# A change to a kernel

A Trainium2 kernel in raw Bass. Each change is traced through the code before it is run; then its result is given, and at the end why.

## The inputs

From the reference program:

~~~python
D_MODEL = 1024
BATCH = 1
SEQ = 1024
DEPTH = 1
DEC_BATCH = 8
DEC_SEQ = 4
PAST_LEN = 8192
PAGE_SIZE = 128
N_BRANCH = 4
BRANCH_W = D_MODEL // 2
CONV_A_W = 3
A_GROUPS = 8
RET_HEADS = 4
RET_DK = BRANCH_W // RET_HEADS
RET_DV = BRANCH_W // RET_HEADS
ROPE_BASE = 10000.0
CONV_C_W = 31
C_GROUPS = 8
ML_HEADS = 4
ML_DK = BRANCH_W // ML_HEADS
CHUNK = 128
EPS = 1e-6
N_IN = 16 * BRANCH_W + 2 * ML_HEADS + N_BRANCH * D_MODEL
kernel_name = "hybrid_gated_parallel_conv_retnet_conformer_mlstm_step"
_drawn_inputs = setup_inputs
def setup_inputs(seed: int = 0) -> dict:
    key = jax.random.key(seed)
    ks = jax.random.split(key, 24)
    W = BRANCH_W
    f32 = jnp.float32
    def nrm(k, shape, s):
        return jax.random.normal(k, shape, f32) * s
    return {
        "x_prompt": nrm(ks[0], (BATCH, SEQ, D_MODEL), 1.0),
        "x_sample": nrm(ks[1], (DEC_BATCH, DEC_SEQ, D_MODEL), 1.0),
        "state_conv_a": nrm(ks[2], (DEPTH, DEC_BATCH, CONV_A_W - 1, W), 1.0),
        "state_ret": nrm(ks[3], (DEPTH, DEC_BATCH, RET_HEADS, RET_DK, RET_DV), 0.1),
        "state_conv_c": nrm(ks[4], (DEPTH, DEC_BATCH, CONV_C_W - 1, W), 1.0),
        "state_mlstm_C": nrm(ks[5], (DEPTH, DEC_BATCH, ML_HEADS, ML_DK, ML_DK), 0.1),
        "state_mlstm_n": nrm(ks[6], (DEPTH, DEC_BATCH, ML_HEADS, ML_DK), 0.1),
        "state_mlstm_m": nrm(ks[7], (DEPTH, DEC_BATCH, ML_HEADS), 1.0),
        "norm_g": 1.0 + nrm(ks[8], (DEPTH, D_MODEL), 0.05),
        "w_in": nrm(ks[9], (DEPTH, D_MODEL, N_IN), D_MODEL ** -0.5),
        "conv_a_w": nrm(ks[10], (DEPTH, CONV_A_W, W), CONV_A_W ** -0.5),
        "conv_c_w": nrm(ks[11], (DEPTH, CONV_C_W, W), CONV_C_W ** -0.5),
        "conv_c_b": nrm(ks[12], (DEPTH, W), 0.02),
        "ln_c_g": 1.0 + nrm(ks[13], (DEPTH, W), 0.05),
        "ln_c_b": nrm(ks[14], (DEPTH, W), 0.02),
        "ret_gn_g": 1.0 + nrm(ks[15], (DEPTH, W), 0.05),
        "ml_gn_g": 1.0 + nrm(ks[16], (DEPTH, W), 0.05),
        "ml_gate_b": jnp.concatenate([nrm(ks[17], (DEPTH, ML_HEADS), 0.1),
                                      jnp.linspace(3.0, 6.0, ML_HEADS, dtype=f32)[None, :]
                                      + nrm(ks[18], (DEPTH, ML_HEADS), 0.1)], axis=-1),
        "w_br": nrm(ks[19], (DEPTH, N_BRANCH, W, D_MODEL), W ** -0.5),
        "w_out": nrm(ks[20], (DEPTH, D_MODEL, D_MODEL), D_MODEL ** -0.5),
        "final_g": 1.0 + nrm(ks[21], (D_MODEL,), 0.05),
    }
def setup_inputs(seed=0):
    import zlib
    import numpy as np
    out = dict(_drawn_inputs(seed))
    spreads = {}
    factors = {'conv_c_b': 8.0, 'ln_c_g': 5.531, 'ln_c_b': 32.543, 'ret_gn_g': 4.073, 'ml_gn_g': 3.991}
    for name, (base, spread) in spreads.items():
        noise = np.random.default_rng([zlib.crc32(name.encode()), seed]).standard_normal(out[name].shape)
        drawn = base * np.exp(spread * noise) if base else spread * noise
        out[name] = __import__('jax').numpy.asarray(drawn.astype(out[name].dtype))
    for name, factor in factors.items():
        out[name] = (out[name] * factor).astype(out[name].dtype)
    return out
~~~

## The kernel

This version passes the check below. Parts that the changes do not touch are left out, as marked.

~~~python
from contextlib import ExitStack
import concourse.bass as bass
from concourse import mybir
F32 = mybir.dt.float32
F32R = mybir.dt.float32r
ALU = mybir.AluOpType
ACT = mybir.ActivationFunctionType
P = 128
D = 1024
KD = D // P
TP, NB, TS = 1024, 8, 4
NS = NB * TS
T = TP + NS
BLK = T // 3
W = 512
HEADS = 4
CH = TP // P
EPS = 1e-6
KSCALE = float(P) ** -0.5
# ... lines 20 to 23 left out
BANKS = 6
KP = 3
V_CW, V_AW, V_CB, V_LG, V_LB, V_RG, V_MG = 0, 31, 34, 35, 36, 37, 38
NV = 39
C_ID = 0
# ... lines 29 to 32 left out
def make_plan():
# ... lines 34 to 39 left out
    def phase(group, tasks):
        first, at = len(units), 0
        for g in group:
            unit(*g)
        blocks = [(u, b) for u in range(first, len(units)) for b in range(3)]
        if not first:
            blocks[:6] = [(u, b) for b in range(3) for u in range(2)]
        for u, b in blocks:
            for half in range(2):
                plan.append(("blk", u, b, half))
                if b == 2 and half:
                    plan.append(("next",))
                plan.extend(tasks.pop(at, ()))
                at += 1
        for more in sorted(tasks):
            plan.extend(tasks[more])
    def spread(steps, start, stride):
        out = {}
        for i, s in enumerate(steps):
            out.setdefault(int(start + i * stride), []).extend(s)
        return out
    def attention(hd):
        t = [[("a", hd, 0)]]
        t += [[("b", hd, c - 1), ("a", hd, c)] for c in range(1, CH)]
        t += [[("b", hd, CH - 1), ("as", hd)], [("bs1", hd), ("pn", hd)], [("bs2", hd)],
              [("pr", hd)], [], [("pt", hd, 0)], [("pt", hd, 1)]]
        return t
    def cols(base, h):
        return ("wa", (base + h * P) // P)
    def mlstm(h):
        return [("mq", cols(5632, h), h), ("mk", cols(6144, h), h), ("mv", cols(6656, h), h), ("mo", cols(7168, h), h)]
    def ret(h):
        return [("rq", cols(2048, h), h + 4), ("rk", cols(2560, h), h + 4), ("rv", cols(3072, h), h + 4)]
    def z(hd):
        return [("z", cols(7680, hd) if hd < 4 else cols(3584, hd - 4), hd)]
    def glu(g):
        return [("cv", cols(4096, g), g), ("cg", cols(4608, g), g)]
    def branch_a(g):
        return [("ac", cols(512, g), g), ("au", cols(1024, g), g), ("ab", cols(0, g), g), ("az", cols(1536, g), g)]
    def project(n, order):
        group = []
# ... lines 81 to 96 stand in the diff
    phase(late(ret(0), z(3)) + p[:1], spread(attention(3), 0, 1.9))
    phase(p[1:], {})
    for h in range(1, 4):
        steps = attention(h + 3)
        tasks = spread(steps[:6], 0, 2)
        tasks.update(spread(steps[6:], 12, 1.3))
        phase(late(ret(h), z(h + 3)), tasks)
    p = project(1, 1)
    phase(late(glu(0), z(7)) + p[:1], spread(attention(7), 0, 1.5))
# ... lines 106 to 124 left out
    extra = []
# ... lines 126 to 146 left out
    for o in order:
        if isinstance(o, int):
            where[o] = len(full)
            full.append(splits[o])
        else:
            full.append((("wo", o[1]), ("keep", o[1])))
    for r in range(RING):
        full.append((("wo", 6 + r), ("last", r)))
    full.append((("wo", 5), ("keep", 5)))
    units = [(k, i, where[s]) for k, i, s in units]
    return units, full, plan
# ... lines 158 to 165 stand in the diff
    n, out = {"A": 0, "V": 0}, []
    for kind, _, _ in UNITS:
        for _ in range(3):
            e = FREES[kind]
            n[e] += 1
            out.append((e, n[e]))
    return out
FREED = freed_counts()
def running(kinds):
    n, out = 0, {}
    for u, (kind, _, _) in enumerate(UNITS):
# ... lines 177 to 187 left out
def hybrid_step(nc, xT, xtok, ngain, wa, wg, wi, wb, wo, vec, fg, gbias, c1, c2, decay, rot, ah, chist, m0, st,
                y, sa_p, sa_s, sc_p, sc_s, o_p, o_s, om_p, om_s):
    ctx = ExitStack()
    with ctx:
        base = -(-nc.sbuf_base // 32) * 32
        spot = [base]
        def at(name, shape, dt, offset):
            return nc.alloc_sbuf_tensor_at(name, shape, dt, offset=offset)
# ... lines 196 to 202 left out
        def sem(name):
            return ctx.enter_context(nc.semaphore(name))
        h_hi = sb("h_hi", [P, KD, T], F32R)
        h_lo = sb("h_lo", [P, KD, T], F32R)
        acc_at = spot[0]
# ... lines 208 to 210 left out
        o_lo = sb("o_lo", [P, HEADS, T], F32R)
        w_hi = [sb(f"w_hi{i}", [P, D], F32R) for i in range(RING)]
        w_lo = [sb(f"w_lo{i}", [P, D], F32R) for i in range(RING)]
        stage = [sb(f"stage{i}", [P, D]) for i in range(RING)]
        cst = sb("cst", [P, C1])
        vc = sb("vc", [P, HEADS, NV])
        eps = sb("eps", [P, 1])
        ng = sb("ng", [P, KD])
# ... lines 219 to 226 stand in the diff
        buf_at = [x_at, x_at + 12 * T]
        zs_at = spot[0]
        zs = sb("zs", [P, T])
        tab_at = spot[0]
        tab = sb("tab", [P, T])
        smp = sb("smp", [P, NB, P + 1])
        rt_at = spot[0]
        rt = sb("rt", [P, CH + 1, P + 1])
        sg_at = spot[0]
        sg = [sb(f"sg{i}", [P, BLK]) for i in range(2)]
        small_at = spot[0]
        rb = at("rb", [P, BLK], F32, sg_at)
        v1s = at("v1s", [P, P + 1], F32, o_at + 12 * T)
        kx = at("kx", [P, NB, P], F32, o_at + 28 * T)
# ... lines 241 to 249 left out
        mv = sb("mv", [P, CH + 1, 2])
# ... lines 251 to 260 left out
        cst2 = sb("cst2", [P, C2])
        assert spot[0] <= o_at
        gif = at("gif", [8, T], F32, zs_at)
# ... lines 264 to 285 left out
        gb = sb("gb", [8, 1])
# ... lines 287 to 314 left out
        bank = [ctx.enter_context(nc.psum_tensor(f"bank{i}", [P, 512], F32)) for i in range(BANKS)]
        tb = ctx.enter_context(nc.psum_tensor("tb", [P, 512], F32))
        pb = ctx.enter_context(nc.psum_tensor("pb", [P, 512], F32))
        ident = cst[:, C_ID:C_ID + P]
        nm_row = nc.dram_tensor("nm_row", [CH * HEADS, P], F32, kind="Internal").ap()
        xt_in = [sem(f"xt_in{i}") for i in range(6)]
        const_in = sem("const_in")
        w_in = [sem(f"w_in{i}") for i in range(RING)]
        hi_done = sem("hi_done")
        lo_done = sem("lo_done")
# ... lines 325 to 338 stand in the diff
        hl_pool = sem("hl_pool")
        act_step = sem("act_step")
        dve_step = sem("dve_step")
# ... lines 342 to 358 left out
        qkv_dve = sem("qkv_dve")
# ... lines 360 to 369 left out
        smp_in = sem("smp_in")
# ... lines 371 to 386 left out
        late_in = sem("late_in")
# ... lines 388 to 400 left out
        def tok(b):
            return slice(b * BLK, (b + 1) * BLK)
# ... lines 403 to 426 left out
        def walk(handlers):
            for step in PLAN:
                if step[0] in handlers:
                    handlers[step[0]](*step[1:])
# ... lines 431 to 445 left out
            def wait(self):
                self.eng.wait_ge(self.s, self.n)
        @block.sync
        def _(sp):
# ... lines 450 to 474 stand in the diff
            for i in range(9):
                r0 = i * P if i < 8 else T - P
                if i >= 2:
                    sp.wait_ge(y_sum, 2 * (i - 1))
                sp.dma_start(xr[i % 2][:, :], xtok[r0:r0 + P, :]).then_inc(xr_in[i % 2], 16)
        @block.tensor
        def _(pe):
# ... lines 482 to 517 stand in the diff
                    pe.wait_ge(olo_done, 4 * info[0] + 4)
                if n >= BANKS:
                    e, c = FREED[n - BANKS]
                    pe.wait_ge(freed[e], c)
                blk_half(u, b, 0)
            def blk_half(u, b, half):
                kind = UNITS[u][0]
                n, nk = place(u, b), (4 if kind == "p" else KD)
                a_hi, a_lo = (o_hi, o_lo) if kind == "p" else (h_hi, h_lo)
                for k in range(nk // 2 * half, nk // 2 * (half + 1)):
# ... lines 528 to 532 left out
                    mm = pe.matmul(out, lo, a_hi[:, k, tok(b)], start=False, stop=(k == nk - 1))
                if half:
                    mm.then_inc(blk_done, 1)
            def m1():
                pe.wait_ge(gate_act, 1)
                for c in range(CH + 1):
                    r = P if c < CH else NS
                    mm = pe.transpose(tb[0:r, 8 * c:8 * c + 8], gif[0:8, seg(c)], ident[0:8, 0:8])
                mm.then_inc(gate_pe, 1)
            def m3():
# ... lines 543 to 546 left out
            def m4():
# ... lines 548 to 551 left out
                pe.transpose(pb[0:4, 288:320], ff[0:NS, 32:36], ident[0:NS, 0:NS]).then_inc(gate_pe, 1)
            def m5():
                pe.wait_ge(gate_dve, 5)
                pe.matmul(tb[0:1, 0:32], cm[1][:, P - 1:P], ident[0:32, 0:32], start=True, stop=True)
                pe.matmul(tb[0:1, 32:64], ft[:, P - 1:P], ident[0:32, 0:32], start=True, stop=True).then_inc(gate_pe, 1)
            def m6():
# ... lines 558 to 561 left out
                for h in range(HEADS):
                    mm = pe.matmul(tb[:, 192 + 8 * h:200 + 8 * h], ident[0:4, h:h + 1].to_broadcast([4, P]), dms[:, :],
                                   start=True, stop=True)
                mm.then_inc(gate_pe, 1)
            def m7():
                pe.wait_ge(gate_dve, 7)
                pe.transpose(pb[:, 0:32], nm[:, :], ident[0:32, 0:32])
                for i in range(3):
                    mm = pe.transpose(pb[0:NS, 32 + 4 * i:36 + 4 * i], rs[:, i, :], ident[0:4, 0:4])
                mm.then_inc(gate_pe, 1)
            def mws():
                pe.wait_ge(gate_dve, 8)
                for h in range(HEADS):
                    mm = pe.matmul(pb[0:NS, h * NS:(h + 1) * NS], ident[0:4, h:h + 1].to_broadcast([4, NS]), rs[:, 0, :],
# ... lines 576 to 598 left out
            def b(hd, c):
                q, _, _, _ = tiles(hd)
# ... lines 601 to 616 left out
            def bs1(hd):
# ... lines 618 to 621 left out
                pe.wait_ge(smp_in, 16 * (hd + 1))
# ... lines 623 to 627 left out
            def state_half(hd, half):
                e = width(hd)
                for i in range(4):
                    out = tb[:, 129 * i:129 * i + e] if i < 3 else pb[:, 258:258 + e]
                    mm = pe.matmul(out, kx[:, 4 * half + i, :], v1s[:, 0:e], start=True, stop=True)
                mm.then_inc(upd_ready, 1)
            def bs2(hd):
                pe.wait_ge(upd_done, 2 * hd + 1)
                state_half(hd, 1)
            def pt(hd, half):
                pe.wait_ge(norm_done, hd + 1)
                if half == 0:
                    pe.wait_ge(upd_done, 2 * hd + 2)
                    for g, t in ((0, tb), (1, pb)):
                        for c in range(4):
                            mm = pe.transpose(t[:, c * P:(c + 1) * P], rt[:, 4 * g + c, 0:P], ident)
                        mm.then_inc(pt_ready, 1)
                else:
                    pe.wait_ge(pt_used, 3 * hd + 1)
                    pe.transpose(tb[:, 0:NS], rt[0:NS, CH, 0:P], ident[0:NS, 0:NS]).then_inc(pt_ready, 1)
            def ln1(b):
                pe.wait_ge(pt_used, 24)
                pe.wait_ge(ln_dve, 4 * b + 1)
                pe.matmul(tb[:, 0:BLK], ones[:, :], lnsq[:, 0, :], start=True, stop=True).then_inc(ln_pe, 1)
# ... lines 652 to 658 stand in the diff
            for i in range(9):
                s = seg(i) if i < 8 else slice(T - P, T)
                pe.wait_ge(fin_lo, i + 3)
                if i < 3:
                    for n in range(3 * NU - BANKS, 3 * NU):
                        if n % BANKS // 2 == i:
                            pe.wait_ge(freed[FREED[n][0]], FREED[n][1])
                if i >= 4:
                    pe.wait_ge(y_sum, 2 * (i - 3))
                for q in range(4):
                    out = ring[2 * (i % 4) + q // 2][:, 256 * (q % 2):256 * (q % 2) + 256]
                    for k in range(KD):
# ... lines 671 to 680 left out
                        mm = pe.matmul(out, h_lo[:, k, s], hi, start=False, stop=(k == KD - 1))
                    if q % 2:
                        mm.then_inc(y_pe, 1)
        @block.scalar
        def _(act):
            own = Chain(act, act_step)
            nxt = [0]
            def split_hi(n):
# ... lines 689 to 691 left out
                if dst[0] == "ring" and dst[1] >= RING:
                    act.wait_ge(blk_done, place(dst[1] - RING, 2) + 1)
                if dst[0] == "last":
                    act.wait_ge(blk_done, place(NU + dst[1] - RING, 2) + 1)
# ... lines 696 to 701 left out
                    act.wait_ge(acc_final, 1)
                act.activation(dst_of(dst, size)[0], stage[n % RING][:, 0:size], ACT.Copy).then_inc(hi_done, 1)
            def next_():
# ... lines 705 to 749 stand in the diff
                    act.wait_ge(sg_used, n - 1)
                act.activation(sg[n % 2][:, :], src, ACT.Sigmoid).then_inc(sg_ready, 1)
            def blk(u, b):
# ... lines 753 to 766 stand in the diff
                    if kind in ("mo", "rv") and b == 2:
                        act.wait_ge(freed["A"], FREED[n][1])
                        act.sem_inc(qkv_act, 1)
                elif kind in ("z", "az", "cz"):
                    if kind == "z" and b == 0 and 3 <= info[0] < 7:
                        act.wait_ge(qkv_dve, info[0] + 2)
                    sigmoid_to_sg(u, b, ps)
                elif kind in ("cv", "ac"):
# ... lines 775 to 777 left out
                    act.activation(cb[:, tok(b)], ps, ACT.Copy).then_inc(freed["A"], 1)
                elif kind == "cg":
                    sigmoid_to_sg(u, b, ps)
                    act.wait_ge(sg_ready, SGN[(u, b)] + 1)
                    act.sem_inc(freed["A"], 1)
                elif kind == "g":
                    m = GN[(u, b)]
                    if m >= 3:
                        act.wait_ge(gs_used, m - 2)
                    if info[1] == 0 and info[0] >= 2:
# ... lines 788 to 794 stand in the diff
                own(act.activation(ef[:, :], lf[:, :], ACT.Exp, scale=-1.0))
                own.wait()
                act.activation(ef[:, :], ef[:, :], ACT.Ln, bias=1.0).then_inc(gate_act, 1)
            def m7():
# ... lines 799 to 801 left out
            def mw(c):
                act.wait_ge(gate_dve, 9 + c)
                act.activation(wt[:, c, :, :], wt[:, c, :, :], ACT.Exp).then_inc(gate_act, 1)
            def mws():
                act.wait_ge(gate_dve, 17)
                act.activation(wts[:, :, :], wts[:, :, :], ACT.Exp).then_inc(gate_act, 1)
            def a(hd, c):
                _, ws, _ = head(hd)
# ... lines 810 to 829 left out
            def b(hd, c):
                inter, _, _ = head(hd)
# ... lines 832 to 835 left out
                if c:
                    act.activation(t1[0:r, 0:e], pb[0:r, P + 1:P + 1 + e], ACT.Copy, scale=inter(c)[0:r]).then_inc(t1_ready, 1)
# ... lines 838 to 841 left out
            def bs1(hd):
                inter, _, _ = head(hd)
# ... lines 844 to 847 left out
            def pr(hd):
                act.wait_ge(var_done, hd + 1)
                act.activation(rstd[:, :], mv[:, :, 1], ACT.Sqrt, bias=eps[:, :]).then_inc(sd_done, 1)
            def split_out(n, src, k):
                act.wait_ge(gated, n + 1)
                act.activation(o_hi[:, k, :], src[:, :], ACT.Copy).then_inc(ohi_done, 1)
            def pt(hd, half):
                if half:
                    split_out(hd, zs, hd % 4)
            def tap0(g):
# ... lines 858 to 863 left out
                for src, dst in zip(taps_of(ext[g % 2], 0, CW), halves(cc[g])):
                    act.activation(dst, src, ACT.Identity, scale=vc[:, g, V_CW:V_CW + 1],
                                   bias=vc[:, g, V_CB:V_CB + 1]).then_inc(tap0_done, 1)
# ... lines 867 to 872 left out
            def ln2(b):
                act.wait_ge(ln_pe, 2 * b + 2)
                act.activation(lnr[:, :], pb[:, 0:BLK], ACT.Sqrt, bias=eps[:, :]).then_inc(ln_act, 1)
            def ln3(g):
                act.wait_ge(ln_dve, 12 + g)
                act.activation(sl[:, :], cc[g][:, :], ACT.Sigmoid, scale=vc[:, g, V_LG:V_LG + 1],
                               bias=vc[:, g, V_LB:V_LB + 1]).then_inc(ln_act, 1)
            def blk_and_out(u, b, half):
                if not half:
                    return
                blk(u, b)
                kind, info, _ = UNITS[u]
                if b == 2 and kind in ("az", "cz"):
                    g = info[0]
                    split_out((8 if kind == "az" else 12) + g, ta if kind == "az" else cc[g], g)
            def fin_first(part):
                act.wait_ge(blk_done, place(LASTG, 2) + 1)
                act.wait_ge(acc_done, 21 + part)
# ... lines 891 to 897 stand in the diff
                next_()
            act.wait_ge(acc_final, 1)
            def fin(i):
                s = seg(i)
                act.activation(h_hi[:, :, s], acc[:, :, s], ACT.Copy).then_inc(fin_hi, 1)
            for i in range(9):
                if i + 2 < 9:
                    fin(i + 2)
# ... lines 906 to 908 left out
                act.activation(squares[:, :], yt[i % 2][:, :], ACT.Square, accum_out=ss[:, i, 0:1]).then_inc(y_sq, 1)
                act.wait_ge(y_sq, i + 1)
                act.activation(ss[:, i, 1:2], ss[:, i, 0:1], ACT.Sqrt, scale=1.0 / D, bias=eps[:, :]).then_inc(y_act, 1)
# ... lines 912 to 917 left out
        def _(pool):
            nxt = [0]
            def split_lo(n):
# ... lines 921 to 924 left out
                pool.tensor_tensor(lo, stage[n % RING][:, 0:size], hi.bitcast(F32), ALU.subtract).then_inc(lo_done, 1)
            def next_():
                if nxt[0] < NSPL:
                    split_lo(nxt[0])
# ... lines 929 to 951 stand in the diff
                pool.wait_ge(cn_final, 2 * hd + 2)
                pool.dma_start(o_p[hd], cn[hd % 2][:, :]).then_inc(cn_out[hd % 2], 16)
                if hd < 7:
                    pool.wait_ge(smp_out, 16 * (hd + 1))
                    pool.dma_start(smp[:, :, :], st[hd + 1]).then_inc(smp_in, 16)
            def split_out(n, src, k):
                pool.wait_ge(ohi_done, n + 1)
                pool.tensor_tensor(o_lo[:, k, :], src[:, :], o_hi[:, k, :].bitcast(F32), ALU.subtract).then_inc(olo_done, 1)
            def pr(hd):
# ... lines 961 to 964 left out
            def pt(hd, half):
                if half:
                    split_out(hd, zs, hd % 4)
            def blk(u, b, half):
                if not half:
                    return
                kind, info, _ = UNITS[u]
# ... lines 972 to 999 left out
            def m7():
# ... lines 1001 to 1003 left out
            def m6():
                pool.wait_ge(gate_dve, 7)
                pool.dma_start(nm_row[:, :], nm[:, :]).then_inc(nm_out, 16)
# ... lines 1007 to 1013 stand in the diff
            for i in range(2):
                pool.wait_ge(cn_out[i], 16 * 4)
                pool.wait_ge(ext_out[i], 64)
            pool.wait_ge(misc_out, 16 * 4)
        @block.vector
# ... lines 1019 to 1061 stand in the diff
            own(dve.memset(ex[:, :, :], 0.0))
            own(dve.memset(ff[:, :], 0.0))
            own(dve.memset(aa[:, :], 0.0))
# ... lines 1065 to 1068 left out
            def rotate(ps, dst, b, n):
# ... lines 1070 to 1074 left out
                TT(rb[hw:P, :], ps[hw:P, :], c, ALU.mult).then_inc(freed["V"], 1)
                own.wait()
                own(TT(dst[0:hw, :], dst[0:hw, :], rb[0:hw, :], ALU.subtract))
                dve.wait_ge(freed["V"], FREED[n][1])
                own(TT(dst[hw:P, :], dst[hw:P, :], rb[hw:P, :], ALU.add))
                own.wait()
            def blk(u, b, half):
                if not half:
                    return
                kind, info, _ = UNITS[u]
# ... lines 1085 to 1091 stand in the diff
                    dve.wait_ge(blk_done, n + 1)
                    if kind == "mk":
                        free(dve.tensor_scalar(qkv[hd % 2][:, 1, tok(b)], ps, KSCALE, None, ALU.mult))
                    else:
                        free(dve.tensor_copy(qkv[hd % 2][:, 2, tok(b)], ps))
                        if b == 2:
                            dve.wait_ge(freed["V"], FREED[n][1])
                            dve.sem_inc(qkv_dve, 1)
                elif kind in ("rq", "rk"):
                    hd = info[0]
                    dve.wait_ge(blk_done, n + 1)
                    dve.wait_ge(tab_in, 16)
                    rotate(ps, qkv[hd % 2][:, 0 if kind == "rq" else 1, tok(b)], b, n)
                    if kind == "rk" and b == 2:
                        dve.sem_inc(qkv_dve, 1)
                elif kind == "z":
# ... lines 1108 to 1111 left out
                    TT(zs[:, tok(b)], ps, sg[m % 2][:, :], ALU.mult).then_inc(sg_used, 1)
                    dve.wait_ge(sg_used, m + 1)
                    dve.sem_inc(freed["V"], 1)
                elif kind == "cg":
                    g, m = info[0], SGN[(u, b)]
                    dve.wait_ge(sg_ready, m + 1)
                    dve.wait_ge(freed["A"], FREED[n - 3][1])
# ... lines 1119 to 1130 left out
                elif kind == "au":
                    g = info[0]
                    dve.wait_ge(blk_done, n + 1)
                    dve.wait_ge(freed["A"], FREED[n - 3][1])
# ... lines 1135 to 1144 left out
                    dve.sem_inc(freed["V"], 1)
# ... lines 1146 to 1171 left out
                    dve.sem_inc(freed["V"], 1)
# ... lines 1173 to 1184 left out
                        dve.sem_inc(freed["V"], 1)
# ... lines 1186 to 1189 left out
                        dve.sem_inc(freed["V"], 1)
# ... lines 1191 to 1194 left out
            def m1():
# ... lines 1196 to 1204 left out
            def m2():
# ... lines 1206 to 1213 left out
            def m3():
# ... lines 1215 to 1221 left out
            def m4():
# ... lines 1223 to 1254 left out
            def m5():
# ... lines 1256 to 1265 left out
            def m6():
# ... lines 1267 to 1274 left out
            def m7():
# ... lines 1276 to 1290 left out
            def mw(c):
# ... lines 1292 to 1300 left out
            def mws():
# ... lines 1302 to 1372 left out
            def bs2(hd):
# ... lines 1374 to 1397 left out
            def pr(hd):
# ... lines 1399 to 1407 left out
            def pt(hd, half):
                gain = vc[:, hd % 4, (V_MG if hd < 4 else V_RG):(V_MG if hd < 4 else V_RG) + 1]
# ... lines 1410 to 1456 left out
            def ln3(g):
# ... lines 1458 to 1461 left out
                own(TT(cc[g][:, :], cc[g][:, :], sl[:, :], ALU.mult))
# ... lines 1463 to 1465 left out
                a(hd, CH)
            def fin_first(part):
                for i in range(2):
# ... lines 1469 to 1475 stand in the diff
            dve.sem_inc(acc_final, 1)
            def fin(i):
                s = seg(i)
                dve.wait_ge(fin_hi, i + 3)
                TT(h_lo[:, :, s], acc[:, :, s], h_hi[:, :, s].bitcast(F32), ALU.subtract).then_inc(fin_lo, 1)
            dve.wait_ge(late_in, 32)
            for i in range(9):
# ... lines 1483 to 1487 left out
                for q in range(2):
                    dve.wait_ge(y_pe, 2 * i + q + 1)
                    s = slice(512 * q, 512 * q + 512)
                    TT(yt[i % 2][:, s], (bank + [tb, pb])[2 * (i % 4) + q][:, :], xr[i % 2][:, s], ALU.add).then_inc(y_sum, 1)
                dve.wait_ge(y_act, i + 1)
                dve.reciprocal(ss[:, i, 1:2], ss[:, i, 1:2]).then_inc(y_rec, 1)
# ... lines 1494 to 1496 left out
                dve.scalar_tensor_tensor(yo[i % 2][:, :], yt[i % 2][:, :], ss[:, i, 1:2], fgb[:, :], ALU.mult,
                                         ALU.mult).then_inc(y_done, 1)
def _constants(np):
# ... lines 1500 to 1515 left out
    c2 = np.zeros((P, C2), f)
# ... lines 1517 to 1588 left out
~~~

## The check

Each version is built for the chip and then run in the instruction-level simulator with its race detector on. The run must end, and the outputs must be finite and agree with the reference within bounds. A version can fail by a data race, a semaphore race, a deadlock, NaN or inf, wrong values, a read of memory that it has not written, or a refusal by the build. The simulator fills memory that was never written with NaN and refuses most reads of bytes that still belong to an earlier tile.

## Change 1, to the kernel above

~~~diff
--- before.py
+++ after.py
@@ -81,16 +81,28 @@
         for j in range(KD):
             group += [("g", ("wg", n * KD + j), order, j), ("p", ("wb", n * KD + j), order, j)]
         return group
-    gates = {10: [("m1",)], 11: [("m2",)], 14: [("m3",)], 15: [("m4",)], 19: [("m5",)], 22: [("m6",)], 24: [("m7",)]}
+    gates = {16: [("m1",)], 17: [("m2",)], 20: [("m3",)], 22: [("m4",)], 25: [("m5",)], 28: [("m6",)], 30: [("m7",)]}
     for c in range(0, CH, 2):
-        gates[28 + c // 2] = [("mw", c), ("mw", c + 1)]
-    gates[32] = [("mws",)]
-    phase([("if", ("wi", 0))] + mlstm(0)[:2] + z(0) + mlstm(0)[2:], gates)
+        gates[33 + c // 2] = [("mw", c), ("mw", c + 1)]
+    gates[37] = [("mws",)]
+    for b in range(3):
+        gates.setdefault(19 + 2 * b, []).append(("renorm", b))
+    gates[3] = [("scale", 0)]
+    gates[4] = [("recip", 1)]
+    gates[7] = [("spread", 0), ("scale", 1)]
+    gates[8] = [("recip", 2)]
+    gates[9] = [("sumsq", 1)]
+    gates[11] = [("scale", 2)]
+    gates[12] = [("spread", 1)]
+    gates[13] = [("sumsq", 2)]
+    gates[15] = [("spread", 2)]
+    raw = [(k + "0", s, 0) for k, s, _ in mlstm(0)[:3]]
+    phase([("if", ("wi", 0))] + raw + z(0) + mlstm(0)[3:], gates)
     def late(group, late_unit):
         return group[:2] + late_unit + group[2:]
     for h in range(1, 4):
         if h == 1:
-            phase(mlstm(1), spread(attention(0), 1, 1.55))
+            phase(mlstm(1), spread(attention(0), 3, 1.45))
         else:
             phase(late(mlstm(h), z(h - 1)), spread(attention(h - 1), 0, 2.05))
     p = project(3, 0)
@@ -158,8 +170,11 @@
 UNITS, SPLITS, PLAN = make_plan()
 NU, NSPL = len(UNITS), len(SPLITS)
 LASTG = max(u for u in range(NU) if UNITS[u][0] == "g")
-FREES = {k: "A" for k in ("mq", "mo", "if", "rv", "cv", "cg", "ac", "g")}
-FREES |= {k: "V" for k in ("mk", "mv", "rq", "rk", "z", "au", "ab", "az", "cz", "p")}
+FREES = {k: "A" for k in ("mq", "mo", "rv", "cv", "cg", "ac", "g")}
+FREES |= {k: "V" for k in ("if", "mq0", "mk0", "mv0", "mk", "mv", "rq", "rk", "z", "au", "ab", "az", "cz", "p")}
+RAW = 4
+ROWS = [list(range(3 * g, 3 * g + 3)) for g in range(3)]
+XQ = 5
 def place(u, b):
     return 2 * b + u if u < 2 else 3 * u + b
 def freed_counts():
@@ -219,8 +234,8 @@
         ss = sb("ss", [P, 9, 2])
         x_at = spot[0]
         xt = at("xt", [P, 3, KD, BLK], F32, o_at)
-        sq = [at(f"sq{i}", [P, KD, BLK], F32, acc_at + 4 * KD * BLK * i) for i in range(2)]
-        rstd_b = at("rstd_b", [P, T], F32, acc_at + 8 * KD * BLK)
+        xq = [at(f"xq{i}", [P, D], F32, acc_at + 4 * D * i) for i in range(XQ)]
+        rstd_b = at("rstd_b", [P, T], F32, acc_at + 4 * D * XQ)
         ones = sb("ones", [P, P])
         x_at = spot[0]
         qkv = [sb(f"qkv{i}", [P, 3, T]) for i in range(2)]
@@ -325,14 +340,16 @@
         blk_done = sem("blk_done")
         freed = {"A": sem("freed_by_act"), "V": sem("freed_by_dve")}
         ones_set = sem("ones_set")
+        raw_hi = sem("raw_hi")
+        raw_lo = sem("raw_lo")
+        xq_in = [sem(f"xq_in{i}") for i in range(XQ)]
         sq_done = sem("sq_done")
-        ss_done = sem("ss_done")
         sqrt_done = sem("sqrt_done")
-        hg_act = sem("hg_act")
-        half_sum = sem("half_sum")
-        hn_pool = sem("hn_pool")
+        recip_done = sem("recip_done")
+        spread_done = sem("spread_done")
+        spread_used = sem("spread_used")
         hn_dve = sem("hn_dve")
-        recip_done = sem("recip_done")
+        gif_done = sem("gif_done")
         ng_in = sem("ng_in")
         hh_done = sem("hh_done")
         hl_dve = sem("hl_dve")
@@ -450,25 +467,36 @@
             def tile(n):
                 ap = src_of(SPLITS[n][0])
                 sp.dma_start(stage[n % RING][:, 0:ap.shape[-1]], ap).then_inc(w_in[n % RING], 16)
-            for i in range(6):
+            def feature_rows(i):
                 b, k0 = i // 2, 4 * (i % 2)
                 sp.dma_start(xt[:, b, k0:k0 + 4, :], xT[b, :, k0:k0 + 4, :]).then_inc(xt_in[i], 16)
-                if i == 1:
-                    sp.dma_start(ng[:, :], ngain).then_inc(ng_in, 16)
-                    tile(0)
-                if i == 3:
-                    tile(1)
+            def token_rows(i):
+                r = P if i < CH else NS
+                if i >= XQ:
+                    sp.wait_ge(sq_done, i - XQ + 1)
+                sp.dma_start(xq[i % XQ][0:r, :], xtok[i * P:i * P + r, :]).then_inc(xq_in[i % XQ], 16)
+            sp.dma_start(ng[:, :], ngain).then_inc(ng_in, 16)
+            tile(0)
+            feature_rows(0)
+            feature_rows(1)
+            tile(1)
+            feature_rows(2)
+            feature_rows(3)
             sp.dma_start(cst[:, :], c1).then_inc(const_in, 16)
             sp.dma_start(vc[:, :, :], vec).then_inc(const_in, 16)
             sp.dma_start(m0t[:, :], m0).then_inc(const_in, 16)
             sp.dma_start(gb[:, :], gbias).then_inc(const_in, 16)
+            for i in range(3):
+                token_rows(i)
+            feature_rows(4)
+            feature_rows(5)
+            sp.dma_start(cst2[:, :], c2).then_inc(late_in, 16)
             for n in range(2, NSPL):
                 sp.wait_ge(lo_done, n - RING + 1)
                 tile(n)
                 if n == 2:
-                    sp.wait_ge(hn_dve, 3)
-                    sp.wait_ge(hn_pool, 3)
-                    sp.dma_start(cst2[:, :], c2).then_inc(late_in, 16)
+                    for i in range(3, 9):
+                        token_rows(i)
             sp.wait_ge(blk_done, 3 * NU)
             sp.wait_ge(olo_done, 16)
             sp.dma_start(fgb[:, :], fg.partition_broadcast(P)).then_inc(late_in, 16)
@@ -482,36 +510,34 @@
             def keep_busy(n):
                 for _ in range(n):
                     pe.matmul(bank[4][:, 0:P], ones[:, :], ones[:, :], start=True, stop=True)
-            def mean(b):
-                if b == 0:
-                    for i in range(2):
-                        keep_busy((12, 5)[i])
-                        pe.wait_ge(half_sum, i + 1)
-                        mm = pe.matmul(tb[:, 0:BLK], ones[:, :], sq[0][:, 4 * i, :], start=(i == 0), stop=(i == 1))
-                    mm.then_inc(ss_done, 1)
-                    return
-                for k in range(KD):
-                    if k % 4 == 0:
-                        pe.wait_ge(sq_done, 2 * b + k // 4 + 1)
-                    mm = pe.matmul((pb if b == 1 else bank[5])[:, 0:BLK], ones[:, :],
-                                   sq[b % 2][:, k, :], start=(k == 0), stop=(k == KD - 1))
-                mm.then_inc(ss_done, 1)
+            def spread(g):
+                pe.wait_ge(recip_done, g + 1)
+                if g == 0:
+                    pe.wait_ge(const_in, 64)
+                if g == 2:
+                    pe.wait_ge(spread_used, 1)
+                for j, i in enumerate(ROWS[g]):
+                    r = P if i < CH else NS
+                    mm = pe.matmul((tb, pb, tb)[g][:, j * P:j * P + r], ss[0:r, i, 1:2].to_broadcast([r, P]), ident[0:r, 0:r],
+                                   start=True, stop=True)
+                mm.then_inc(spread_done, 1)
             pe.wait_ge(ones_set, 1)
-            mean(0)
-            keep_busy(12)
-            mean(1)
-            keep_busy(14)
+            keep_busy(15)
             def blk(u, b, half):
                 kind, info, s = UNITS[u]
                 n = place(u, b)
                 if half:
+                    if u == 0:
+                        pe.wait_ge(raw_lo, 8 * b + 8)
                     blk_half(u, b, 1)
                     if n == 0:
-                        mean(2)
+                        keep_busy(5)
                     return
                 if b == 0:
                     pe.wait_ge(lo_done, s + 1)
                 if u == 0:
+                    pe.wait_ge(raw_lo, 8 * b + 4)
+                if u == RAW:
                     pe.wait_ge(hl_dve, b + 1)
                     pe.wait_ge(hl_pool, b + 1)
                 if kind == "p" and b == 0 and info[1] == 0:
@@ -652,7 +678,7 @@
             def ln2(b):
                 pe.wait_ge(ln_dve, 4 * b + 3)
                 pe.matmul(pb[:, 0:BLK], ones[:, :], lnsq[:, 0, :], start=True, stop=True).then_inc(ln_pe, 1)
-            walk({"blk": blk, "m1": m1, "m3": m3, "m4": m4, "m5": m5, "m6": m6, "m7": m7, "mws": mws,
+            walk({"blk": blk, "spread": spread, "m1": m1, "m3": m3, "m4": m4, "m5": m5, "m6": m6, "m7": m7, "mws": mws,
                   "a": a, "b": b, "as": as_, "bs1": bs1, "bs2": bs2, "pt": pt, "ln1": ln1, "ln2": ln2})
             ring = bank + [tb, pb]
             pe.wait_ge(lo_done, NSPL - 3)
@@ -705,45 +731,37 @@
                 if nxt[0] < NSPL:
                     split_hi(nxt[0])
                     nxt[0] += 1
-            def square(i):
+            def raw(i):
                 b, k0 = i // 2, 4 * (i % 2)
                 act.wait_ge(xt_in[i], 16)
-                if b == 2:
-                    act.wait_ge(ss_done, 1)
-                act.activation(sq[b % 2][:, k0:k0 + 4, :], xt[:, b, k0:k0 + 4, :], ACT.Square).then_inc(sq_done, 1)
-            def root(b):
-                act.wait_ge(ss_done, b + 1)
-                act.activation(rstd_b[:, tok(b)], (tb, pb, bank[5])[b][:, 0:BLK], ACT.Sqrt, scale=0.5,
+                for k in range(k0, k0 + 4):
+                    act.activation(h_hi[:, k, tok(b)], xt[:, b, k, :], ACT.Copy, scale=ng[:, k:k + 1]).then_inc(raw_hi, 1)
+            def sumsq(g):
+                for i in ROWS[g]:
+                    r = P if i < CH else NS
+                    act.wait_ge(xq_in[i % XQ], 16 * (i // XQ + 1))
+                    act.activation(xq[i % XQ][0:r, :], xq[i % XQ][0:r, :], ACT.Square, accum_out=ss[0:r, i, 0:1]).then_inc(sq_done, 1)
+                act.wait_ge(sq_done, 3 * g + 3)
+                act.activation(ss[:, 3 * g:3 * g + 3, 1], ss[:, 3 * g:3 * g + 3, 0], ACT.Sqrt, scale=1.0 / D,
                                bias=eps[:, :]).then_inc(sqrt_done, 1)
-            def upper(b):
-                for ready, ks in ((hn_pool, slice(0, KP)), (hn_dve, slice(KP, KD))):
-                    act.wait_ge(ready, b + 1)
+            def renorm(b):
+                act.wait_ge(blk_done, place(RAW - 1, b) + 1)
+                act.wait_ge(hn_dve, b + 1)
+                for ks in (slice(0, KP), slice(KP, KD)):
                     act.activation(h_hi[:, ks, tok(b)], xt[:, b, ks, :], ACT.Copy).then_inc(hh_done, 1)
-            def gain(b):
-                act.wait_ge(sq_done, 2 * b + 1)
-                for k in range(KP):
-                    mul = act.activation(xt[:, b, k, :], xt[:, b, k, :], ACT.Copy, scale=ng[:, k:k + 1])
-                mul.then_inc(hg_act, 1)
-            act.wait_ge(ones_set, 2)
+            act.wait_ge(ones_set, 3)
             own(act.activation(ss[:, 0, 1:2], eps[:, :], ACT.Sqrt))
-            square(0)
-            square(1)
+            own.wait()
             act.wait_ge(ng_in, 16)
-            gain(0)
             next_()
-            root(0)
-            square(2)
-            square(3)
-            gain(1)
-            upper(0)
-            root(1)
+            raw(0)
+            raw(1)
             next_()
-            square(4)
-            square(5)
-            gain(2)
-            upper(1)
-            root(2)
-            upper(2)
+            raw(2)
+            raw(3)
+            sumsq(0)
+            raw(4)
+            raw(5)
             def sigmoid_to_sg(u, b, src):
                 n = SGN[(u, b)]
                 if n >= 2:
@@ -753,14 +771,10 @@
                 kind, info, _ = UNITS[u]
                 n = place(u, b)
                 ps = bank[n % BANKS][:, 0:BLK]
-                if kind in ("mk", "mv", "rq", "rk", "au", "ab", "p"):
+                if kind in ("if", "mq0", "mk0", "mv0", "mk", "mv", "rq", "rk", "au", "ab", "p"):
                     return
                 act.wait_ge(blk_done, n + 1)
-                if kind == "if":
-                    if b == 0:
-                        act.wait_ge(const_in, 64)
-                    act.activation(gif[0:8, tok(b)], ps[0:8, :], ACT.Identity, bias=gb[:, :]).then_inc(freed["A"], 1)
-                elif kind in ("mq", "mo", "rv"):
+                if kind in ("mq", "mo", "rv"):
                     hd = info[0]
                     dst = {"mq": qkv[hd % 2][:, 0], "mo": ob[hd % 2][:, :], "rv": qkv[hd % 2][:, 2]}[kind]
                     act.activation(dst[:, tok(b)], ps, ACT.Copy).then_inc(freed["A"], 1)
@@ -788,7 +802,7 @@
                         act.wait_ge(olo_done, 4 * info[0] + 4)
                     act.activation(gs[info[0]][:, tok(b)], ps, ACT.Sigmoid).then_inc(freed["A"], 1)
             def m1():
-                act.wait_ge(freed["A"], place(0, 2) + 1)
+                act.wait_ge(gif_done, 3)
                 act.sem_inc(gate_act, 1)
             def m2():
                 act.wait_ge(gate_dve, 2)
@@ -891,7 +905,7 @@
                 for i in range(2):
                     ks = slice(7 * part, 7 + part)
                     act.activation(h_hi[:, ks, seg(i)], acc[:, ks, seg(i)], ACT.Copy).then_inc(fin_hi, 1)
-            walk({"fin": fin_first, "blk": blk_and_out, "next": next_, "extra": lambda i: next_(), "m1": m1, "m2": m2, "m7": m7, "mw": mw,
+            walk({"fin": fin_first, "blk": blk_and_out, "next": next_, "extra": lambda i: next_(), "sumsq": sumsq, "renorm": renorm, "m1": m1, "m2": m2, "m7": m7, "mw": mw,
                   "mws": mws, "a": a, "b": b, "as": as_, "bs1": bs1, "pr": pr, "pt": pt, "tap0": tap0,
                   "ln1": ln1, "ln2": ln2, "ln3": ln3})
             while nxt[0] < NSPL:
@@ -929,23 +943,15 @@
                     nxt[0] += 1
             pool.memset(ones[:, :], 1.0 / W).then_inc(ones_set, 1)
             pool.memset(eps[:, :], EPS).then_inc(ones_set, 1)
-            pool.dma_start(smp[:, :, :], st[0]).then_inc(smp_in, 16)
-            def normal(b):
-                pool.wait_ge(hg_act, b + 1)
-                pool.wait_ge(recip_done, b + 1)
-                pool.tensor_tensor(xt[:, b, 0:KP, :], xt[:, b, 0:KP, :],
-                                   rstd_b[:, tok(b)].unsqueeze(1).to_broadcast([P, KP, BLK]), ALU.mult).then_inc(hn_pool, 1)
-            def lower(b):
+            pool.memset(ss[:, :, :], 1.0).then_inc(ones_set, 1)
+            def renorm(b):
                 pool.wait_ge(hh_done, 2 * b + 1)
                 pool.tensor_tensor(h_lo[:, 0:KP, tok(b)], xt[:, b, 0:KP, :], h_hi[:, 0:KP, tok(b)].bitcast(F32),
                                    ALU.subtract).then_inc(hl_pool, 1)
             next_()
-            normal(0)
-            lower(0)
             next_()
-            for b in (1, 2):
-                normal(b)
-                lower(b)
+            pool.wait_ge(xt_in[5], 16)
+            pool.dma_start(smp[:, :, :], st[0]).then_inc(smp_in, 16)
             def upd(hd):
                 pool.wait_ge(upd_done, 2 * hd + 2)
                 pool.dma_start(o_s[hd], smp[:, :, :]).then_inc(smp_out, 16)
@@ -1007,7 +1013,7 @@
                 pool.wait_ge(nm_out, 16)
                 pool.dma_start(wt[:, :, :, :].rearrange("p c h t -> p (c h t)"),
                                nm_row[:, :].rearrange("r t -> (r t)").partition_broadcast(P)).then_inc(nm_spread, 16)
-            walk({"blk": blk, "next": next_, "extra": lambda i: next_(), "m6": m6, "m7": m7, "bs2": upd, "pr": pr, "pt": pt})
+            walk({"blk": blk, "next": next_, "extra": lambda i: next_(), "renorm": renorm, "m6": m6, "m7": m7, "bs2": upd, "pr": pr, "pt": pt})
             while nxt[0] < NSPL:
                 next_()
             pool.wait_ge(smp_out, 16 * 8)
@@ -1019,43 +1025,49 @@
         def _(dve):
             own = Chain(dve, dve_step)
             TT = dve.tensor_tensor
-            def lower(b):
+            def raw(b):
+                for k in range(KD):
+                    dve.wait_ge(raw_hi, 8 * b + k + 1)
+                    dve.scalar_tensor_tensor(h_lo[:, k, tok(b)], xt[:, b, k, :], ng[:, k:k + 1], h_hi[:, k, tok(b)].bitcast(F32),
+                                             ALU.mult, ALU.subtract).then_inc(raw_lo, 1)
+            def inverse(g):
+                dve.wait_ge(sqrt_done, g + 1)
+                dve.reciprocal(ss[:, 3 * g:3 * g + 3, 1], ss[:, 3 * g:3 * g + 3, 1]).then_inc(recip_done, 1)
+            def spread_out(g):
+                dve.wait_ge(spread_done, g + 1)
+                n = sum(P if i < CH else NS for i in ROWS[g])
+                dve.tensor_copy(rstd_b[:, 3 * P * g:3 * P * g + n], (tb, pb, tb)[g][:, 0:n]).then_inc(spread_used, 1)
+                dve.wait_ge(spread_used, g + 1)
+            def recip(g):
+                inverse(g)
+                spread_out(g)
+            def scale(b):
+                for k in range(KD):
+                    own(dve.scalar_tensor_tensor(xt[:, b, k, :], xt[:, b, k, :], ng[:, k:k + 1], rstd_b[:, tok(b)], ALU.mult,
+                                                 ALU.mult))
+                own.wait()
+                dve.sem_inc(hn_dve, 1)
+            def renorm(b):
                 dve.wait_ge(hh_done, 2 * b + 2)
                 TT(h_lo[:, KP:KD, tok(b)], xt[:, b, KP:KD, :], h_hi[:, KP:KD, tok(b)].bitcast(F32),
                    ALU.subtract).then_inc(hl_dve, 1)
-            def root(b):
-                dve.wait_ge(sqrt_done, b + 1)
-                dve.reciprocal(rstd_b[:, tok(b)], rstd_b[:, tok(b)]).then_inc(recip_done, 1)
-            for i in range(2):
-                q = sq[0][:, 4 * i:4 * i + 4, :]
-                dve.wait_ge(sq_done, i + 1)
-                own(TT(q[:, 0:2, :], q[:, 0:2, :], q[:, 2:4, :], ALU.add))
-                own.wait()
-                TT(q[:, 0, :], q[:, 0, :], q[:, 1, :], ALU.add).then_inc(half_sum, 1)
+                if b == 2:
+                    dve.wait_ge(hl_dve, 3)
+                    dve.wait_ge(hl_pool, 3)
+                    sample_zeros()
             dve.wait_ge(ng_in, 16)
-            root(0)
-            for b in range(3):
-                dve.wait_ge(recip_done, b + 1)
-                dve.wait_ge(xt_in[2 * b], 16)
-                dve.wait_ge(xt_in[2 * b + 1], 16)
-                for k in range(KP, KD):
-                    own(dve.scalar_tensor_tensor(xt[:, b, k, :], xt[:, b, k, :], ng[:, k:k + 1], rstd_b[:, tok(b)], ALU.mult,
-                                                 ALU.mult))
-                own.wait()
-                dve.sem_inc(hn_dve, 1)
-                lower(b)
-                if b < 2:
-                    root(b + 1)
+            raw(0)
+            raw(1)
+            inverse(0)
+            raw(2)
+            spread_out(0)
             dve.wait_ge(const_in, 64)
-            dve.wait_ge(hl_dve, 3)
-            dve.wait_ge(hl_pool, 3)
             def sample_zeros():
                 own(dve.memset(v1s[:, :], 0.0))
                 own(dve.memset(kx[:, :, :], 0.0))
                 own.wait()
                 own(dve.memset(v1s[0:NS, P:P + 1], 1.0))
                 own.wait()
-            sample_zeros()
             own(dve.memset(v1[:, P:P + 1], 1.0))
             own(dve.memset(qm[:, :], 0.0))
             own(dve.memset(gg[:, :, :], 0.0))
@@ -1085,7 +1097,22 @@
                 n = place(u, b)
                 ps = bank[n % BANKS][:, 0:BLK]
                 free = lambda ins: ins.then_inc(freed["V"], 1)
-                if kind in ("if", "mq", "mo", "rv", "cv", "ac", "g"):
+                if kind in ("mq", "mo", "rv", "cv", "ac", "g"):
+                    return
+                if kind in ("if", "mq0", "mk0", "mv0"):
+                    dve.wait_ge(blk_done, n + 1)
+                    r = rstd_b[:, tok(b)]
+                    if kind == "if":
+                        free(TT(gif[0:8, tok(b)], ps[0:8, :], r[0:8], ALU.mult))
+                        dve.wait_ge(freed["V"], FREED[n][1])
+                        dve.tensor_scalar(gif[0:8, tok(b)], gif[0:8, tok(b)], gb[:, :], None, ALU.add).then_inc(gif_done, 1)
+                    elif kind == "mk0":
+                        free(dve.scalar_tensor_tensor(qkv[0][:, 1, tok(b)], ps, KSCALE, r, ALU.mult, ALU.mult))
+                    else:
+                        free(TT(qkv[0][:, 0 if kind == "mq0" else 2, tok(b)], ps, r, ALU.mult))
+                    if kind == "mv0" and b == 2:
+                        dve.wait_ge(freed["V"], FREED[n][1])
+                        dve.sem_inc(qkv_dve, 1)
                     return
                 if kind in ("mk", "mv"):
                     hd = info[0]
@@ -1469,7 +1496,7 @@
                     ks = slice(7 * part, 7 + part)
                     dve.wait_ge(fin_hi, 2 * part + i + 1)
                     TT(h_lo[:, ks, seg(i)], acc[:, ks, seg(i)], h_hi[:, ks, seg(i)].bitcast(F32), ALU.subtract).then_inc(fin_lo, 1)
-            walk({"fin": fin_first, "blk": blk, "m1": m1, "m2": m2, "m3": m3, "m4": m4, "m5": m5, "m6": m6, "m7": m7, "mw": mw, "mws": mws,
+            walk({"fin": fin_first, "blk": blk, "recip": recip, "scale": scale, "renorm": renorm, "m1": m1, "m2": m2, "m3": m3, "m4": m4, "m5": m5, "m6": m6, "m7": m7, "mw": mw, "mws": mws,
                   "a": a, "b": b, "as": as_, "bs1": bs1, "bs2": bs2, "pn": pn, "pr": pr, "pt": pt, "tap": tap,
                   "ln0": ln0, "ln1": ln1, "ln2": ln2, "ln3": ln3})
             own.wait()
~~~

### Trace

1. Hunks in the diff's order.
 - Plan: the gate tasks move later. `scale`, `recip`, `spread`, `sumsq` and `renorm` become plan steps. Units 0 to 3 become `if, mq0, mk0, mv0`, then `z`, `mo`. `attention(0)` starts at 3.
 - `FREES`: `if`, `mq0`, `mk0`, `mv0` go to "V". `RAW=4`, `XQ=5`.
 - SBUF: `sq` is replaced by `xq` (5 x 4096 B at `acc_at`), and `rstd_b` moves to `acc_at+20480`.
 - Semaphores: four go, and ten come (`raw_hi`, `raw_lo`, five `xq_in`, `spread_done`, `spread_used`, `gif_done`).
 - SP: new DMA order, token rows, and `cst2` loaded without its old wait.
 - PE: `spread` into `tb`, `pb`, `tb`; waits on `raw_lo`; the `hl_*` waits now at unit 4.
 - ACT: `raw`, `sumsq`, `renorm`. Pool: `ss` memset and `renorm`. DVE: `raw`, `inverse`, `spread_out`, `scale`, `renorm`, scaled evacuations, `sample_zeros` moved.

2. Arithmetic. RMS scaling commutes with the feature contraction, so a unit fed with x·gain may be multiplied per token afterwards. `h_hi` is the rounded x·ng, and DVE forms `(xt*ng) - h_hi`, which is the low part. The `if` unit takes `ps*r`, then adds `gb`. `mk0` keeps `KSCALE`, while `mq0` and `mv0` have none, as before. The old scale was ones=1/512 times 0.5; the new one is `scale=1.0/D`. These are equal.

3. Spread. The stationary operand is `ss[0:r,i,1:2].to_broadcast([r,P])` and the moving one is `ident[0:r,0:r]`, so out[m,n] = ss[n]. Group 0 covers tokens 0..383, group 1 covers 384..767, and group 2 has 128+128+32 = 288 columns, 768..1055. The copy uses offset `3*P*g` and the same n. Each region is one complete `start`/`stop` group, so clearing bits in the shared bank harms no open accumulation.

4. Does row 8 leave unwritten statistics? Only 32 partitions are written by `accum_out`, yet Sqrt reads `ss[:, 6:9, 0]` on 128. `pool.memset(ss[:, :, :], 1.0)` with `ones_set` 3, awaited by ACT, fills them. ACT's own table-warming write to `ss[:,0,1:2]` is fenced by `own.wait()`, and Sqrt waits `sq_done` 3g+3 after the squares.

5. `xq` slots. Row 5 takes slot 0 after `sq_done` 1, and ACT waits `xq_in[0]` 32. Row 8 takes slot 3 after `sq_done` 4, the square of row 3. One DMA per semaphore is in flight, so the sixteen partial increments of two DMAs cannot mix, the case the Trainium skill's DMA page warns of.

6. `FREED` and `place`. Places run (0,0)=0, (1,0)=1, (0,1)=2, up to (1,2)=5. `FREED` lists unit 0 three times and then unit 1, so both must share an engine. Both are "V", giving counts 1..6 in the order in which DVE frees. Unit 2 gives 7..9, unit 3 gives 10..12, and `mo` is A 1..3. The counts agree.

7. Deadlock, first trips. Plan indices: n=0 at 0,1; n=1 at 2,3; n=2 at 4,5; n=3 at 6,7; n=4 at 8,9; n=5 at 10,11; unit 2 at 12..17; unit 3 at 18..23; unit 4 from 24. PE runs n=0..3 on `raw_lo` up to 16, then `spread(0)` at 7, which needs `recip_done` 1. DVE does `inverse(0)` before `raw(2)`, so this is met, and `spread_out(0)` then passes.

8. Middle. DVE at 4 executes `recip(1)`: it needs `sqrt_done` 2 and `spread_done` 2. ACT reaches `sumsq(1)` at 9, after `next_` there, which needs `blk_done` 5 (n=4). PE's n=4 needs only `raw_lo` 24, given in DVE's prologue. Row 5 needs `sq_done` 1 and tile 2's `lo_done`, both from earlier work. PE reaches `spread(1)` at 12 after n=6, which waits V1, freed at DVE index 1. Weight split 2 comes from Pool at 9. No cycle.

9. Last. DVE at 8 executes `recip(2)`: ACT's `sumsq(2)` is at 13 and its split at 11 needs `blk_done` 6. PE reaches `spread(2)` at 15 after n=7, which waits V2, freed at DVE index 3. Tile 3 follows row 8, whose wait `sq_done` 4 is met inside `sumsq(1)` at ACT index 9, before ACT needs tile 3 at 11. This also clears.

10. Does DVE read `rstd_b` before it is written? (0,0) and (1,0) need columns 0..351, present. (0,1) at 5 needs up to 703, and `recip(1)` at 4 is before it. (0,2) at 9 needs up to 1055, and `recip(2)` is at 8. `spread_out` waits its own `spread_used`, which fences the same-engine read.

11. PSUM reuse. `spread(2)` waits `spread_used` 1 before rewriting `tb`. m1 rewrites `tb` after `gate_act` 1, which follows `gif_done` 3, issued by DVE after `spread_used` 3. `pb` is read in `spread_out(1)`, earlier in the same chain. `keep_busy` writes `bank[4]`, and place 4 is issued later by PE itself.

12. Renormalising in place. `scale(b)` overwrites `xt[:, b]`; its raw readers are ACT (proved by `raw_hi`) and DVE itself, earlier and behind its own `spread_used` wait. ACT's `renorm(b)` waits `blk_done` 10+b, so PE's in-order matmuls of units 0..3 on that block are complete, and `hn_dve` b+1. Pool waits `hh_done` 2b+1, DVE 2b+2, in ACT's issue order (KP rows, then the rest). Unit 4 waits `hl_dve` and `hl_pool` b+1. Plan slots 19, 21, 23 precede 24.

13. `gif` and `gb`. The bias add waits `FREED[n][1]` = n+1 for the product and `const_in` 64 from the prologue. `gif` shares `zs_at` with `zs`; z's first write is at 25, m1 to m4 at 16 to 22. The inner lines of those tasks are left out.

14. `qkv_dve` for head 0: `mv0` at b=2 waits V12, then increments; `mq0`, `mk0` precede it on DVE, so a single count covers all three. `qkv_act` still comes from `mo`.

15. Removed waits. `cst2` no longer waits for normalisation, and the memsets of `qm`, `gg`, `ex`, `ff`, `aa` now precede the end of `xt`, `xq` and `rstd_b`. `v1s` and `kx` at `o_at+12T` and `o_at+28T` lie in `xt` (32T bytes), and their zeros moved behind `hl_dve` 3 and `hl_pool` 3. `cst2` sits below `o_at`; `xq` plus `rstd_b` end at `acc_at+24704` of 33792. Its exact offset, and those of the memset targets and gate temporaries, are in left-out lines, so overlap stays undecided.

16. Operands. PSUM inputs of the new DVE instructions number at most one each. Pool touches only SBUF. `late_in` 16 can only be `cst2`, as `fgb` is issued near the end.

17. Weighing. Values, counts and wait order close. The riskiest access is the in-place rewrite of `h_hi`/`h_lo` under the raw units, closed by `act.wait_ge(blk_done, place(RAW - 1, b) + 1)`. The remaining risk is a data race through an unseen aliasing of `cst2`, a memset target or a gate temporary with `xq`, `rstd_b` or `xt`. No printed line shows one, so a pass is forecast.

Verdict before the run: it passes the check (chance of passing: 73 in 100).

### Result

The version passed the check. It also gave the right result on a Trainium2 chip.

## Why change 1 passed

A near version failed with a data race:

~~~text
RaceCondition: Single-core race (core 0)
WRITE(ss_64) without proper synchronization with prior op WRITE(ss_64) which is Pool instruction #7, but this WRITE is only synchronized with Pool instructions through #6.
Prior Instruction I-13242 :  PL Memset out=[dt.float32@ss_64_set:[[18, 128], [1, 18]]] mode=Const constant=1065353216  update:S[ones_set]++1
Current Instruction I-11210 : ACT Activation wait:S[ones_set]>=2 out=[dt.float32@ss_64_set+1:[[18, 128], [1, 1]]] in=[dt.float32@eps_62_set:[[1, 128], [1, 1]], 0, 1, 0] func=ActivationFunctionType.Sqrt  update:S[act_step]++1
~~~

From that version to this one:

~~~diff
--- before.py
+++ after.py
@@ -248,5 +248,4 @@
         rt_at = spot[0]
         rt = sb("rt", [P, CH + 1, P + 1])
-        sq_out = at("sq_out", [P, D], F32, rt_at)
         sg_at = spot[0]
         sg = [sb(f"sg{i}", [P, BLK]) for i in range(2)]
@@ -742,5 +741,5 @@
                     r = P if i < CH else NS
                     act.wait_ge(xq_in[i % XQ], 16 * (i // XQ + 1))
-                    act.activation(sq_out[0:r, :], xq[i % XQ][0:r, :], ACT.Square, accum_out=ss[0:r, i, 0:1]).then_inc(sq_done, 1)
+                    act.activation(xq[i % XQ][0:r, :], xq[i % XQ][0:r, :], ACT.Square, accum_out=ss[0:r, i, 0:1]).then_inc(sq_done, 1)
                 act.wait_ge(sq_done, 3 * g + 3)
                 act.activation(ss[:, 3 * g:3 * g + 3, 1], ss[:, 3 * g:3 * g + 3, 0], ACT.Sqrt, scale=1.0 / D,
@@ -751,6 +750,7 @@
                 for ks in (slice(0, KP), slice(KP, KD)):
                     act.activation(h_hi[:, ks, tok(b)], xt[:, b, ks, :], ACT.Copy).then_inc(hh_done, 1)
-            act.wait_ge(ones_set, 2)
+            act.wait_ge(ones_set, 3)
             own(act.activation(ss[:, 0, 1:2], eps[:, :], ACT.Sqrt))
+            own.wait()
             act.wait_ge(ng_in, 16)
             next_()
@@ -760,5 +760,4 @@
             raw(2)
             raw(3)
-            act.wait_ge(ones_set, 3)
             sumsq(0)
             raw(4)
~~~

The easiest place to break was the shared statistics tile `ss`. The change adds `pool.memset(ss[:, :, :], 1.0)` as Pool's third increment of `ones_set`, while ACT's first instruction writes `ss[:, 0, 1:2]` to warm the Sqrt table. The passing line is `act.wait_ge(ones_set, 3)`: it stands before that Sqrt, so all three memsets are complete.

The near version waited there for only 2 and put the wait for 3 just before `sumsq(0)`. Its message names exactly this pair: Memset I-13242 on `ss_64_set` and Activation I-11210 with `wait:S[ones_set]>=2`, "only synchronized with Pool instructions through #6" while the memset is #7. The rule comes from the message: two writes of the same bytes by two engines need a wait that covers the earlier one. The added `own.wait()` fences ACT's own warming write; no message tests it. The repair also writes the squares in place in `xq` and not in `sq_out`; the message does not concern that tile.

In the near version the later wait for 3 still ordered `sumsq(0)`, whose Sqrt rewrites `ss[:, 0:3, 1]`, so either order of the two early writes likely leaves the same values on a chip (not run).

Three other risks close by printed waits: `place(RAW - 1, b) + 1` before `h_hi` is rewritten, `hn_dve` before `xt` is copied, and `spread_used` 1 before `tb` is reused.

The trace in hindsight. The forecast was right. Step 4 came nearest to the case that the near version exposes: it named ACT's wait for `ones_set` 3 and the `own.wait()`, but it used the wait only for the unwritten statistics of row 8 and did not say that the wait must stand before the warming write, because the memset writes the same bytes. Step 17 ranked the `h_hi`/`h_lo` rewrite as riskiest instead; that closes too, with `blk_done` 10, 11 and 12 for the three blocks.

Steps 8 and 9 use `blk_done` 5 and 6, which rest on RING being 2; its definition is left out, though the tiles `6 + r` beside `wo` 5 with KD of 8 imply it. Steps 13 and 15 left the gate tasks' inner lines and the offsets of `cst2`, the memset targets and the temporaries open. The pass settles those doubts for the simulator; the separate chip run shows only a right result there.

To carry over. When a memset is added behind an existing counting semaphore, check that the first access to those bytes on every other engine, even a dummy table-warming write, waits for the new count, or for work that itself stands behind such a wait, and not only for the old count.
